# A change to a kernel

A Trainium2 kernel in Tile for eight cores. Each change is traced through the code before it is run; then its result is given, and at the end why.

## The inputs

From the reference program:

~~~python
D_MODEL = 1024
BATCH = 1
SEQ = 1024
DEPTH = 1
CONV_WIDTH = D_MODEL // 2
CONV_K = 3
N_HEADS = 4
HEAD_DIM = D_MODEL // 16
V_DIM = 2 * HEAD_DIM
ATTN_WIDTH = N_HEADS * V_DIM
N_BRANCH = 2
D_FF = 4 * D_MODEL
Q_BLOCK = 128
EPS = 1e-6
IN_WIDTH = 3 * CONV_WIDTH + 3 * ATTN_WIDTH + N_BRANCH * D_MODEL
kernel_name = "hybrid_shortconv_diffattn_alibi_encoder"
_drawn_inputs = setup_float32
def setup_float32(seed: int = 0) -> dict:
    key = jax.random.key(0)
    ks = jax.random.split(key, 12)
    f32 = jnp.float32
    n = lambda k, shp: jax.random.normal(k, shp, dtype=f32)
    return {
        "x": n(ks[0], (BATCH, SEQ, D_MODEL)),
        "w_in": n(ks[1], (DEPTH, D_MODEL, IN_WIDTH)) * D_MODEL ** -0.5,
        "b_gate": 0.01 * n(ks[2], (DEPTH, N_BRANCH, D_MODEL)),
        "conv_w": n(ks[3], (DEPTH, CONV_K, CONV_WIDTH)) * CONV_K ** -0.5,
        "w_conv_out": n(ks[4], (DEPTH, CONV_WIDTH, D_MODEL)) * CONV_WIDTH ** -0.5,
        "lambda_qk": 0.1 * n(ks[5], (DEPTH, 4, HEAD_DIM)),
        "subln_g": 1.0 + 0.02 * n(ks[6], (DEPTH, V_DIM)),
        "w_attn_out": n(ks[7], (DEPTH, ATTN_WIDTH, D_MODEL)) * ATTN_WIDTH ** -0.5,
        "w_o": n(ks[8], (DEPTH, D_MODEL, D_MODEL)) * D_MODEL ** -0.5,
        "norm_g": 1.0 + 0.02 * n(ks[9], (DEPTH, 4, D_MODEL)),
        "w_ff1": n(ks[10], (DEPTH, D_MODEL, D_FF)) * D_MODEL ** -0.5,
        "w_ff2": n(ks[11], (DEPTH, D_FF, D_MODEL)) * D_FF ** -0.5,
    }
def setup_float32(seed=0):
    import zlib
    import numpy as np
    out = dict(_drawn_inputs(seed))
    spreads = {}
    factors = {'b_gate': 8.0, 'subln_g': 5.575}
    for name, (base, spread) in spreads.items():
        noise = np.random.default_rng([zlib.crc32(name.encode()), seed]).standard_normal(out[name].shape)
        drawn = base * np.exp(spread * noise) if base else spread * noise
        out[name] = __import__('jax').numpy.asarray(drawn.astype(out[name].dtype))
    for name, factor in factors.items():
        out[name] = (out[name] * factor).astype(out[name].dtype)
    return out
def setup_inputs():
    return {k: jnp.asarray(v).astype(jnp.bfloat16) for k, v in setup_float32(0).items()}
~~~

## The kernel

This version passes the check below.

~~~python
import numpy as np
import ml_dtypes
import concourse.bass as bass
from concourse import mybir
from concourse.replica_groups import (
    CoreAddress,
    get_dma_mask_from_physical,
    logical_to_physical_core_id,
)
BF = mybir.dt.bfloat16
F32 = mybir.dt.float32
AF = mybir.ActivationFunctionType
ALU = mybir.AluOpType
AX = mybir.AxisListType
DEPTH = 4
GROUPS = [list(range(8))]
NH = 4
EPS = 1e-6
def input_shard_spec():
    return {}
def _tables():
    bf = ml_dtypes.bfloat16
    ident = np.eye(128, dtype=np.float32).astype(bf)
    qaug = np.zeros((33, 1024), np.float32)
    kaug = np.zeros((NH, 33, 1024), np.float32)
    kaug[:, 32, :] = 1.0
    dd = np.zeros((NH, 128, 128), np.float32)
    a = np.arange(128, dtype=np.float32)
    for r in range(8):
        sl = slice(r * 128, (r + 1) * 128)
        qaug[3 * r, sl] = 1.0
        qaug[3 * r + 1, sl] = 1.0
        qaug[3 * r + 2, sl] = a
    for h in range(NH):
        s = 2.0 ** (-8.0 * (h + 1) / NH)
        dd[h] = -s * np.abs(a[:, None] - a[None, :])
        for r in range(8):
            for kb in range(8):
                if r == kb:
                    continue
                sg = 1.0 if r > kb else -1.0
                sl = slice(kb * 128, (kb + 1) * 128)
                kaug[h, 3 * r, sl] = sg * s * a
                kaug[h, 3 * r + 1, sl] = sg * s * 128.0 * (kb - r)
                kaug[h, 3 * r + 2, sl] = -sg * s
    return ident, qaug.astype(bf), kaug.astype(bf), dd.astype(bf)
def kernel(tc, ins, outs):
    nc = tc.nc
    x, out = ins["x"][0], outs[0][0]
    w_in, b_gate, conv_w = ins["w_in"][0], ins["b_gate"][0], ins["conv_w"][0]
    w_co, lqk, subg = ins["w_conv_out"][0], ins["lambda_qk"][0], ins["subln_g"]
    w_ao, w_o, ng = ins["w_attn_out"][0], ins["w_o"][0], ins["norm_g"][0]
    w1, w2 = ins["w_ff1"][0], ins["w_ff2"][0]
    ident_np, qaug_np, kaug_np, dd_np = _tables()
    ident_d = nc.inline_tensor(ident_np, name="identtab")
    qaug_d = nc.inline_tensor(qaug_np, name="qaugtab")
    kaug_d = nc.inline_tensor(kaug_np.reshape(NH * 33, 1024), name="kaugtab")
    q_ = np.arange(128)
    pair_d = nc.inline_tensor((q_[:, None] % 64 == q_[None, :] % 64).astype(np.float32), name="pairtab")
    dd_d = nc.inline_tensor(dd_np.reshape(NH * 128, 128), name="ddtab")
    V, S, G, T, Y = nc.vector, nc.scalar, nc.gpsimd, nc.tensor, nc.sync
    ET = mybir.EngineType
    from contextlib import ExitStack
    with ExitStack() as st:
        cst = st.enter_context(tc.sbuf_pool(name="cst", bufs=1))
        big = st.enter_context(tc.sbuf_pool(name="big", bufs=1))
        wts = st.enter_context(tc.sbuf_pool(name="wts", bufs=1))
        act = st.enter_context(tc.sbuf_pool(name="act", bufs=1))
        wk = st.enter_context(tc.sbuf_pool(name="wk", bufs=2))
        pmm = st.enter_context(tc.psum_pool(name="pmm", bufs=5))
        ptr = st.enter_context(tc.psum_pool(name="ptr", bufs=3))
        def mmt(name="mm"):
            return pmm.tile([128, 512], F32, name=name, tag="mm")
        def trt(name="tr"):
            return ptr.tile([128, 1024], BF, name=name, tag="tr")
        def act_t(name="ac"):
            return ptr.tile([128, 512], F32, name=name, tag="tr")
        zr = act.tile([128, 4, 128], BF, name="zr")
        gr = [act.tile([128, 8, 128], BF, name=f"gr{n}") for n in range(2)]
        orv = act.tile([128, 8, 128], BF, name="orv")
        uT = [big.tile([128, 4, 8, 128], BF, name=f"uT{h}", tag=f"b{2 + h}") for h in range(2)]
        ccm = tc.collective(
            replica_groups=GROUPS, shared_outs=[zr[:], gr[0][:], gr[1][:], orv[:], uT[1][:]], sems=5)
        cc = ccm.__enter__()
        st.enter_context(tc.manual_schedule(engines={ET.PE, ET.SP, ET.Activation, ET.DVE, ET.Pool}))
        xr = big.tile([128, 4, 1024], BF, name="xr", tag="b0")
        xown = big.tile([128, 1024], BF, name="xown", tag="b1")
        uown = act.tile([128, 8, 128], BF, name="uown", tag="t4")
        def load_x(i):
            if i < 4:
                Y.dma_start(out=xr[:, i, :], in_=x[i * 128:(i + 1) * 128, :])
            else:
                Y.dma_start(out=xown[:], in_=x[bass.ds((pid & 3) * 128 + 512, 128), :])
        load_x(0)
        pid = Y.partition_id()
        head = pid // 2
        win = wts.tile([128, 8, 704], BF, name="win", tag="win")
        w_in_v = w_in.rearrange("(t p) c -> p t c", p=128)
        bases = {0: 1536, 64: 2048, 256: 512, 320: 0, 384: 1024}
        def load_w(c0, dma=Y.dma_start):
            dma(out=win[:, :, c0:c0 + 64], in_=w_in_v[:, :, bass.ds(pid * 64 + bases[c0], 64)])
        def load_wg(n, dma=Y.dma_start):
            dma(out=win[:, :, 448 + n * 128:576 + n * 128],
                in_=w_in_v[:, :, bass.ds(pid * 128 + 3072 + n * 1024, 128)])
        g0 = cst.tile([128, 8], BF, name="g0")
        ident = cst.tile([128, 128], BF, name="ident")
        S.dma_start(out=ident[:], in_=ident_d[:, :])
        g0r = cst.tile([8, 128], BF, name="g0r")
        S.dma_start(out=g0r[:], in_=ng[0, :].rearrange("(t p) -> t p", p=128))
        load_x(4)
        load_x(1)
        load_w(0)
        load_w(64)
        load_x(2)
        load_x(3)
        Y.dma_start(out=win[:, :, 128:256], in_=w_in_v[:, :, bass.ds(head * 128 + 2560, 128)])
        kT = act.tile([128, 1024], BF, name="kT", tag="t2")
        qT = act.tile([128, 1024], BF, name="qT", tag="t1")
        Y.dma_start(out=qT[64:97, :], in_=qaug_d[:, :])
        Y.dma_start(out=kT[64:97, :], in_=kaug_d[bass.ds(head * 33, 33), :])
        ddt = cst.tile([128, 128], BF, name="ddt")
        Y.dma_start(out=ddt[:], in_=dd_d[bass.ds(head * 128, 128), :])
        bgb = cst.tile([128, 2], BF, name="bgb")
        cwb = cst.tile([128, 3], BF, name="cwb")
        lqb = cst.tile([128, 4, 64], BF, name="lqb")
        sgb = cst.tile([128, 1], BF, name="sgb")
        xo = act.tile([128, 1024], BF, name="xo")
        pairt = cst.tile([128, 128], F32, name="pairt")
        gb3 = cst.tile([128, 512], BF, name="gb3")
        gb = [cst.tile([128, 1024], BF, name=f"gb{gi}") for gi in (1, 2)]
        wco = wts.tile([128, 4, 1024], BF, name="wco")
        wao = wts.tile([128, 4, 1024], BF, name="wao")
        wo = wts.tile([128, 8, 1024], BF, name="wo", tag="wo")
        w1t = [wts.tile([128, 8, 512], BF, name=f"w1_{c}", tag=f"w1_{c}") for c in range(8)]
        wcov = w_co.rearrange("(r t q) c -> t r q c", t=4, q=16)
        waov = w_ao.rearrange("(t p) c -> p t c", p=128)
        wov = w_o.rearrange("(t p) c -> p t c", p=128)
        w1v = w1.rearrange("(t p) c -> p t c", p=128)
        w2v = w2.rearrange("(t p) c -> p t c", p=128)
        flight = []
        def paced(out, in_):
            d = Y.dma_start(out=out, in_=in_)
            if len(flight) >= DEPTH:
                tc.add_manual_dep(d.ins, flight[-DEPTH].ins.name,
                                  mybir.DependencyInfo(mybir.DependencyClass.Sync,
                                                       mybir.DependencyReason.DATA), reason="pace")
            flight.append(d)
        half = cst.tile([128, 1], F32, name="half")
        V.memset(half[:], -0.5)
        inner = act.tile([128, 514], BF, name="inner", tag="t9")
        hcs = act.tile([128, 512], BF, name="hcs")
        V.memset(hcs[:], 0.0)
        warm0 = mmt("warm0")
        for t in range(11):
            T.matmul(warm0[:], hcs[:, 0:128], hcs[:], start=True, stop=True)
        V.memset(inner[0:64, 0:1], 0.0)
        V.memset(inner[64:128, 513:514], 0.0)
        vt = act.tile([128, 8, 130], BF, name="vt", tag="t7")
        V.memset(vt[:, :, 128:130], 1.0)
        def rstd_of(ms_, n, name):
            r = wk.tile([128, n], F32, name=name, tag="rstr", bufs=4)
            t = wk.tile([128, n], F32, name=name + "t", tag="rst")
            G.tensor_scalar(t[:], ms_, EPS, None, ALU.add)
            G.tensor_tensor(r[:], t[:], half[:].broadcast_to([128, n]), ALU.pow)
            return r
        g0f = cst.tile([128, 8], F32, name="g0f")
        def fold(c0, n, ks=range(8)):
            for kt in ks:
                V.tensor_scalar(win[:, kt, c0:c0 + n], win[:, kt, c0:c0 + n], g0f[:, kt:kt + 1], None, ALU.mult)
        sqj = act.tile([128, 1024], BF, name="sqj")
        def x_tile(i):
            return xr[:, i, :] if i < 4 else xown[:]
        def x_stat(i):
            ssq = wk.tile([128, 1], F32, name="ssq", tag="ssq", bufs=4)
            S.activation(sqj[:], x_tile(i), AF.Square, scale=1.0 / 32, accum_out=ssq[:])
            return rstd_of(ssq[:], 1, "rx")
        def x_scale(i, r):
            V.tensor_scalar(x_tile(i), x_tile(i), r[:], None, ALU.mult)
        def x_tr(i):
            xt = x_tile(i)
            p = trt()
            for kt in range(8):
                T.transpose(p[:, kt * 128:(kt + 1) * 128], xt[:, kt * 128:(kt + 1) * 128], ident[:])
            return p
        def x_evac(i, p):
            dst = (uT[0][:, i] if i < 4 else uown[:]).rearrange("p k r -> p (k r)")
            if i in (2, 3):
                return S.activation(dst, p[:], AF.Copy)
            return V.tensor_copy(dst, p[:])
        def proj_mm(p, c0, hf, ts=slice(0, 4), ks=range(8)):
            for kt in ks:
                T.matmul(p[:, ts.start * 128:ts.stop * 128].rearrange("p (j r) -> p j r", r=128),
                         win[:, kt, c0:c0 + 128], uT[hf][:, ts, kt, :], start=(kt == 0), stop=(kt == 7))
        def qk_evac(p, hf):
            sl = slice(hf * 512, (hf + 1) * 512)
            S.activation(qT[0:64, sl], p[0:64, :], AF.Copy, scale=0.125)
            V.tensor_copy(kT[0:64, sl], p[64:128, :])
        def v_mm(p, i):
            hf, t = divmod(i, 4)
            for kt in range(8):
                m = T.matmul(p[:, t * 128:(t + 1) * 128], uT[hf][:, t, kt, :],
                             win[:, kt, 128:256], start=(kt == 0), stop=(kt == 7))
            return m
        def v_evac(p, hf):
            S.activation(vt[:, hf * 4:(hf + 1) * 4, 0:128], p[:].rearrange("p (t c) -> p t c", t=4), AF.Copy)
        def conv_mm(p, c0, ks=range(8)):
            for kt in ks:
                for hf in range(2):
                    T.matmul(p[hf * 64:(hf + 1) * 64, :].rearrange("p (j r) -> p j r", r=128),
                             win[:, kt, c0:c0 + 64], uT[hf][:, :, kt, :],
                             start=(kt == 0), stop=(kt == 7))
        gT = [act.tile([128, 8, 128], BF, name=f"gT{n}") for n in range(2)]
        bgs = cst.tile([128, 2], F32, name="bgs")
        def gate_evac(p, n, hf):
            S.activation(gT[n][:, hf * 4:(hf + 1) * 4, :].rearrange("p a b -> p (a b)"), p[:],
                         AF.Tanh, scale=0.5, bias=bgs[:, n:n + 1])
        def gate_mm(p, n, hf, ks=range(8)):
            return proj_mm(p, 448 + n * 128, hf, ks=ks)
        pq = [mmt(f"pq{hf}") for hf in range(2)]
        pv_ = [mmt(f"pv{hf}") for hf in range(2)]
        rs = {}
        def fold_pool(c0, n, ks=slice(0, 8)):
            m = ks.stop - ks.start
            G.tensor_tensor(win[:, ks, c0:c0 + n], win[:, ks, c0:c0 + n],
                            g0[:, ks].unsqueeze(2).broadcast_to([128, m, n]), ALU.mult)
        def member(arm, r):
            return logical_to_physical_core_id(arm.logical - arm.logical % 8 + r, arm.node_id_4)
        tr = {}
        for i in (0, 4, 1):
            rs[i] = x_stat(i)
        pg0 = trt("g0t")
        T.transpose(pg0[:, 0:8], g0r[:], ident[0:8, 0:8])
        V.tensor_copy(g0[:], pg0[:, 0:8])
        V.tensor_copy(g0f[:], g0[:])
        x_scale(0, rs[0])
        tr[0] = x_tr(0)
        x_evac(0, tr[0])
        x_scale(4, rs[4])
        tr[4] = x_tr(4)
        fold_pool(0, 64)
        x_scale(1, rs[1])
        sent = x_evac(4, tr[4])
        tr[1] = x_tr(1)
        for arm in tc.SwitchCoreId([ET.Pool], n=128):
            me = arm.logical % 8
            peers = [me // 4 * 4 + j for j in range(4)]
            total = 0
            for r in peers:
                peer = member(arm, r)
                to = CoreAddress.from_physical(peer)
                cc.remote_dma(uT[1][:, me % 4], uown[:], remote_sem=cc.sems[4], pid=to.pnc, routing_id=to.rid,
                              dma_engine_mask=get_dma_mask_from_physical(arm.pa.phys, peer))
                total += bin(get_dma_mask_from_physical(peer, arm.pa.phys)).count("1")
            cc.wait_inc(cc.sems[4], total, acquire=[uT[1][:]])
        fold(64, 64)
        x_evac(1, tr[1])
        for i in (2, 3):
            rs[i] = x_stat(i)
        fold_pool(128, 128, slice(4, 8))
        proj_mm(pq[0], 0, 0, slice(0, 1))
        x_scale(2, rs[2])
        tr[2] = x_tr(2)
        x_evac(2, tr[2])
        proj_mm(pq[0], 0, 0, slice(1, 2))
        x_scale(3, rs[3])
        tr[3] = x_tr(3)
        x_evac(3, tr[3])
        fold(128, 128, range(4))
        v_mm(pv_[0], 0)
        proj_mm(pq[0], 0, 0, slice(2, 3))
        v_mm(pv_[0], 1)
        proj_mm(pq[0], 0, 0, slice(3, 4))
        v_mm(pv_[0], 2)
        qk_evac(pq[0], 0)
        v_mm(pv_[0], 3)
        v_evac(pv_[0], 0)
        proj_mm(pq[1], 0, 1)
        qk_evac(pq[1], 1)
        for i in range(4, 8):
            v_mm(pv_[1], i)
        v_evac(pv_[1], 1)
        flight.extend([sent] * DEPTH)
        for c0 in (320, 384, 256):
            load_w(c0, paced)
        load_wg(0, paced)
        Y.dma_start(out=bgb[:], in_=b_gate[:, bass.ds(pid * 128, 128)].rearrange("n p -> p n"))
        for hf in range(2):
            Y.dma_start(out=cwb[hf * 64:(hf + 1) * 64, :],
                        in_=conv_w[:, bass.ds(pid * 64, 64)].rearrange("n p -> p n"))
        load_wg(1, paced)
        Y.dma_start(out=lqb[:].rearrange("p a b -> p (a b)"),
                    in_=lqk.flatten().unsqueeze(0).broadcast_to([128, 256]))
        Y.dma_start(out=sgb[:], in_=subg.rearrange("o p -> p o"))
        fold_pool(320, 128)
        fold_pool(256, 64)
        fold_pool(448, 128)
        fold_pool(576, 128)
        V.tensor_scalar(bgs[:], bgb[:], 0.5, None, ALU.mult)
        cws = cst.tile([128, 3], F32, name="cws")
        V.tensor_copy(cws[:], cwb[:])
        w2t = [None] * 8
        def load_w2(c):
            if c < 6:
                t = big.tile([128, 4, 1024], BF, name=f"w2_{c}", tag=f"b{c}")
            else:
                t = wts.tile([128, 4, 1024], BF, name=f"w2_{c}", tag=f"w1_{c - 6}")
            w2t[c] = t
            for k in range(4):
                paced(t[:, k, :], w2v[:, c * 4 + k, :])
        pT = [big.tile([128, 8, 512], BF, name=f"pT{hf}", tag=f"b{4 + hf}") for hf in range(2)]
        for gi in (1, 2):
            paced(gb[gi - 1][:], ng[gi, :].unsqueeze(0).broadcast_to([128, 1024]))
        Y.dma_start(out=pairt[:], in_=pair_d[:, :])
        for n in range(2):
            Y.dma_start(out=gb3[n * 64:(n + 1) * 64, :],
                        in_=ng[3, n * 512:(n + 1) * 512].unsqueeze(0).broadcast_to([64, 512]))
        paced(xo[:], x[bass.ds(pid * 128, 128), :])
        for t in range(4):
            paced(wco[:, t, :], wcov[t])
        for t in range(4):
            paced(wao[:, t, :], waov[:, t, :])
        for t in range(8):
            paced(wo[:, t, :], wov[:, t, :])
        for c in range(8):
            for k in range(4):
                paced(w1t[c][:, 2 * k:2 * k + 2, :], w1v[:, 2 * k:2 * k + 2, c * 512:(c + 1) * 512])
        load_w2(0)
        load_w2(1)
        mx = act.tile([128, 8, 2], F32, name="mx")
        mneg = act.tile([128, 8], BF, name="mneg")
        def s1(qb):
            for kh in range(2):
                p = mmt("s1")
                inb = (qb // 4 == kh)
                mm = T.matmul(p[:], qT[0:88, qb * 128:(qb + 1) * 128], kT[0:88, kh * 512:(kh + 1) * 512],
                              start=True, stop=not inb)
                if inb:
                    c = (qb % 4) * 128
                    mm = T.matmul(p[:, c:c + 128], ident[:], ddt[:], start=False, stop=True)
                V.reduce_max(mx[:, qb, kh:kh + 1], p[:], axis=AX.X)
            return mm
        def mrow(hf):
            sl = slice(hf * 4, hf * 4 + 4)
            V.tensor_reduce(mneg[:, sl], mx[:, sl, :], AX.X, ALU.max, negate=True)
            p = mmt("mr")
            for t in range(4):
                qb = hf * 4 + t
                T.matmul(p[:, t * 128:(t + 1) * 128], mneg[:, qb:qb + 1].broadcast_to([128, 128]),
                         ident[:], start=True, stop=True)
            S.activation(qT[96:97, hf * 512:hf * 512 + 256], p[96:97, 0:256], AF.Copy)
            V.tensor_copy(qT[96:97, hf * 512 + 256:(hf + 1) * 512], p[96:97, 256:512])
        def s2(hf, kbs):
            for kb in kbs:
                p = mmt("s2")
                inb = (kb // 4 == hf)
                mm = T.matmul(p[:], kT[0:97, kb * 128:(kb + 1) * 128], qT[0:97, hf * 512:(hf + 1) * 512],
                              start=True, stop=not inb)
                if inb:
                    c = (kb % 4) * 128
                    mm = T.matmul(p[:, c:c + 128], ident[:], ddt[:], start=False, stop=True)
                S.activation(pT[hf][:, kb, :], p[:], AF.Exp)
            return mm
        osend = act.tile([128, 8, 128], BF, name="osend")
        def pv(qb):
            hf, t = divmod(qb, 4)
            po = act_t("po")
            for kb in range(8):
                mm = T.matmul(po[:, 0:130], pT[hf][:, kb, t * 128:(t + 1) * 128], vt[:, kb, :],
                              start=(kb == 0), stop=(kb == 7))
            rl = wk.tile([128, 1], F32, name="rl", tag="rl")
            V.reciprocal(rl[:], po[:, 128:129])
            V.tensor_scalar(osend[:, qb, :], po[:, 0:128], rl[:], None, ALU.mult)
            return mm
        g12 = act.tile([128, 1024], BF, name="g12", tag="t6")
        xg2 = act.tile([128, 1024], BF, name="xg2")
        G.tensor_scalar(gb[0][:], gb[0][:], 0.5, None, ALU.mult)
        G.tensor_tensor(g12[:], gb[0][:], gb[1][:], ALU.mult)
        G.tensor_tensor(xg2[:], xo[:], gb[1][:], ALU.mult)
        s1(0)
        s1(1)
        ph = mmt("ph")
        conv_mm(ph, 320, range(0, 4))
        s1(2)
        conv_mm(ph, 320, range(4, 8))
        S.activation(hcs[:], ph[:], AF.Copy)
        s1(3)
        ph = mmt("ph")
        conv_mm(ph, 384, range(0, 4))
        s1(4)
        conv_mm(ph, 384, range(4, 8))
        mrow(0)
        s1(5)
        V.tensor_tensor(inner[:, 1:513], hcs[:], ph[:], ALU.mult)
        V.tensor_copy(inner[0:64, 513:514], inner[64:128, 1:2])
        V.tensor_copy(inner[64:128, 0:1], inner[0:64, 512:513])
        s2(0, range(0, 2))
        pb = mmt("pb")
        conv_mm(pb, 256, range(0, 4))
        s1(6)
        s2(0, range(2, 4))
        conv_mm(pb, 256, range(4, 8))
        bcs = act.tile([128, 512], BF, name="bcs", tag="t3")
        S.activation(bcs[:], pb[:], AF.Copy)
        s1(7)
        s2(0, range(4, 8))
        pg = mmt("pg")
        gate_mm(pg, 0, 0)
        gate_evac(pg, 0, 0)
        mrow(1)
        cv = [act.tile([128, 512], F32, name=f"cv{i}", tag=f"hb{i}") for i in range(2)]
        zT = act.tile([64, 8, 128], BF, name="zT", tag="t8")
        G.tensor_scalar(cv[0][:], inner[:, 0:512], cws[:, 0:1], None, ALU.mult)
        for t in range(1, 3):
            G.tensor_scalar(cv[1][:], inner[:, t:t + 512], cws[:, t:t + 1], None, ALU.mult)
            G.tensor_tensor(cv[0][:], cv[0][:], cv[1][:], ALU.add)
        for hf in range(2):
            sl = slice(hf * 64, (hf + 1) * 64)
            G.tensor_tensor(zT[:, hf * 4:(hf + 1) * 4, :].rearrange("p a b -> p (a b)"), cv[0][sl, :], bcs[sl, :],
                            ALU.mult)
        inc = cc.remote_dma_broadcast_einops(zr[:], zT[:].rearrange("p s f -> p (s f)"),
                                             remote_sem=cc.sems[0],
                                             rearrange="R (t q) (S f) -> S (R q) t f", sizes={"t": 4, "q": 16})
        cc.wait_inc(cc.sems[0], inc, acquire=[zr[:]])
        pv(0)
        pv(1)
        s2(1, range(0, 2))
        pv(2)
        s2(1, range(2, 4))
        pv(3)
        sgs = cst.tile([128, 1], F32, name="sgs")
        V.tensor_scalar(sgs[:], sgb[:], 0.8, None, ALU.mult)
        lp = cst.tile([128, 2, 64], F32, name="lp")
        V.tensor_tensor(lp[:], lqb[:, 0::2, :], lqb[:, 1::2, :], ALU.mult)
        ls = cst.tile([128, 2], F32, name="ls")
        V.reduce_sum(ls[:], lp[:], axis=AX.X)
        le = cst.tile([128, 2], F32, name="le")
        S.activation(le[:], ls[:], AF.Exp)
        neglam = cst.tile([128, 1], F32, name="neglam")
        V.scalar_tensor_tensor(neglam[:], le[:, 1:2], -0.2, le[:, 0:1], ALU.add, ALU.subtract)
        s2(1, range(4, 6))
        s2(1, range(6, 8))
        pg = mmt("pg")
        gate_mm(pg, 0, 1)
        gate_evac(pg, 0, 1)
        inc = cc.remote_dma_broadcast_einops(gr[0][:], gT[0][:], remote_sem=cc.sems[1],
                                             rearrange="R p S f -> S p R f")
        cc.wait_inc(cc.sems[1], inc, acquire=[gr[0][:]])
        for qb in range(4, 8):
            pv(qb)
        inc = cc.remote_dma_broadcast_einops(orv[:], osend[:], remote_sem=cc.sems[3],
                                             rearrange="R p S f -> S p R f")
        cc.wait_inc(cc.sems[3], inc, acquire=[orv[:]])
        for hf in range(2):
            pg = mmt("pg")
            gate_mm(pg, 1, hf)
            gate_evac(pg, 1, hf)
        pyc = [mmt(f"yc{hh}") for hh in range(2)]
        def y_conv(hh):
            for c4 in range(4):
                c = hh * 4 + c4
                for t in range(4):
                    T.matmul(pyc[hh][:, c4 * 128:(c4 + 1) * 128], wco[:, t, c * 128:(c + 1) * 128], zr[:, t, :],
                             start=(t == 0), stop=(t == 3))
        y_conv(0)
        for c in range(2, 6):
            load_w2(c)
        ovw = orv[:].rearrange("p (h j) f -> p h j f", j=2)
        oc = act.tile([128, 4, 128], BF, name="oc")
        V.scalar_tensor_tensor(oc[:], ovw[:, :, 1, :], neglam[:], ovw[:, :, 0, :], ALU.mult, ALU.add)
        osq = act.tile([128, 4, 128], BF, name="osq")
        oss = act.tile([128, 4], F32, name="oss")
        for h in range(4):
            V.scalar_tensor_tensor(osq[:, h, :], oc[:, h, :], 1.0 / 128, oc[:, h, :], ALU.mult, ALU.mult,
                                   accum_out=oss[:, h:h + 1])
        orr = rstd_of(oss[:], 4, "orr")
        inc = cc.remote_dma_broadcast_einops(gr[1][:], gT[1][:], remote_sem=cc.sems[2],
                                             rearrange="R p S f -> S p R f")
        cc.wait_inc(cc.sems[2], inc, acquire=[gr[1][:]])
        ccm.__exit__(None, None, None)
        y_conv(1)
        pt = trt("ot")
        for h in range(4):
            V.tensor_scalar(oc[:, h, :], oc[:, h, :], orr[:, h:h + 1], None, ALU.mult)
            T.transpose(pt[:, h * 128:(h + 1) * 128], oc[:, h, :], ident[:])
        oT = act.tile([128, 4, 128], BF, name="oT")
        V.tensor_scalar(oT[:].rearrange("p a b -> p (a b)"), pt[:, 0:512], sgs[:], None, ALU.mult)
        mg0 = act.tile([128, 8, 128], BF, name="mg0", tag="t8")
        for hh in range(2):
            V.scalar_tensor_tensor(mg0[:, hh * 4:(hh + 1) * 4, :], gr[0][:, hh * 4:(hh + 1) * 4, :], 1.0,
                                   pyc[hh][:].rearrange("p (c f) -> p c f", c=4), ALU.add, ALU.mult)
        mg1 = act.tile([128, 8, 128], BF, name="mg1", tag="t1")
        mg = act.tile([128, 8, 128], BF, name="mg", tag="t2")
        for hh in range(2):
            p = mmt("ya")
            for c4 in range(4):
                c = hh * 4 + c4
                for t in range(4):
                    T.matmul(p[:, c4 * 128:(c4 + 1) * 128], wao[:, t, c * 128:(c + 1) * 128], oT[:, t, :],
                             start=(t == 0), stop=(t == 3))
            sl = slice(hh * 4, (hh + 1) * 4)
            V.scalar_tensor_tensor(mg1[:, sl, :], gr[1][:, sl, :], 1.0,
                                   p[:].rearrange("p (c f) -> p c f", c=4), ALU.add, ALU.mult)
            V.tensor_tensor(mg[:, sl, :], mg0[:, sl, :], mg1[:, sl, :], ALU.add)
        cols = [(0, 512), (512, 384), (896, 128)]
        mp = [act_t("mp0"), act_t("mp1"), mmt("mp2")]
        for t in range(4):
            for n in (0, 1):
                a, w = cols[n]
                T.matmul(mp[n][:, 0:w], mg[:, t, :], wo[:, t, a:a + w], start=(t == 0), stop=False)
        for n in range(3):
            a, w = cols[n]
            for t in range(4 if n < 2 else 0, 8):
                T.matmul(mp[n][:, 0:w], mg[:, t, :], wo[:, t, a:a + w], start=(t == 0), stop=(t == 7))
        hp = [mmt("hp0"), mmt("hp1")]
        for n in range(2):
            for c in range(4):
                T.matmul(hp[n][:, c * 128:(c + 1) * 128], xg2[:, (n * 4 + c) * 128:(n * 4 + c + 1) * 128], ident[:],
                         start=(c == 0), stop=False)
        warm = mmt("warm")
        for t in range(5):
            T.matmul(warm[:], ident[:], wo[:, t, 0:512], start=True, stop=True)
        ms = act.tile([128, 4], F32, name="ms")
        V.memset(ms[:, 3:4], EPS)
        msum = act.tile([128, 1], F32, name="msum")
        m12 = act.tile([128, 1024], BF, name="m12", tag="t3")
        for n in range(3):
            a, w = cols[n]
            S.activation(sqj[:, 0:w], mp[n][:, 0:w], AF.Square, scale=0.5 / 32, accum_out=ms[:, n:n + 1])
            if n == 2:
                V.reduce_sum(msum[:], ms[:], axis=AX.X)
            V.tensor_tensor(m12[:, a:a + w], mp[n][:, 0:w], g12[:, a:a + w], ALU.mult)
        mr = act.tile([128, 1], F32, name="mr")
        G.tensor_tensor(mr[:], msum[:], half[:], ALU.pow)
        hb = [act.tile([128, 512], F32, name=f"hb{g}", tag=f"hb{g}") for g in range(2)]
        hss = act.tile([128, 2], F32, name="hss")
        hT = act.tile([128, 8, 128], BF, name="hT", tag="t4")
        dg = act.tile([128, 128], BF, name="dg")
        V.tensor_scalar(dg[:], ident[:], mr[:], None, ALU.mult)
        for n in range(2):
            for c in range(4):
                T.matmul(hp[n][:, c * 128:(c + 1) * 128], m12[:, (n * 4 + c) * 128:(n * 4 + c + 1) * 128], dg[:],
                         start=False, stop=(c == 3))
        S.activation(hT[:, 4:8, :].rearrange("p a b -> p (a b)"), hp[1][:], AF.Copy)
        V.tensor_copy(hT[:, 0:4, :].rearrange("p a b -> p (a b)"), hp[0][:])
        for g in range(2):
            for n in range(3):
                a, w = cols[n]
                i, b = (0, a) if n == 0 else (1, a - 512)
                dst = hb[g][i * 64:(i + 1) * 64, b:b + w]
                src = slice(g * 64, (g + 1) * 64)
                V.scalar_tensor_tensor(dst, mp[n][src, 0:w], mr[src, :], gb[0][src, a:a + w], ALU.mult, ALU.mult)
                V.tensor_tensor(dst, dst, xo[src, a:a + w], ALU.add)
            S.activation(sqj[:, 0:512], hb[g][:], AF.Square, accum_out=hss[:, g:g + 1])
        aT = wts.tile([128, 32, 128], BF, name="aT", tag="win")
        for c in range(8):
            p = mmt("f1")
            for f in range(4):
                for kt in range(8):
                    T.matmul(p[:, f * 128:(f + 1) * 128], w1t[c][:, kt, f * 128:(f + 1) * 128], hT[:, kt, :],
                             start=(kt == 0), stop=(kt == 7))
            if c == 4:
                ph = act_t("hs")
                T.matmul(ph[:, 0:2], pairt[:], hss[:], start=True, stop=True)
                msh = act.tile([128, 2], F32, name="msh")
                V.tensor_scalar(msh[:], ph[:, 0:2], 1.0 / 1024, EPS, ALU.mult, ALU.add)
                em = act.tile([128, 2], F32, name="em")
                V.scalar_tensor_tensor(em[:], msh[:], EPS, msh[:], ALU.mult, ALU.mult)
            rl_ = wk.tile([128, 512], BF, name="relu", tag="relu")
            S.activation(rl_[:], p[:], AF.Relu)
            V.tensor_tensor(aT[:, c * 4:(c + 1) * 4, :].rearrange("p a b -> p (a b)"), rl_[:], rl_[:], ALU.mult)
        load_w2(6)
        load_w2(7)
        oall = wts.tile([128, 2, 8, 512], BF, name="oall", tag="wo")
        ob = act.tile([128, 2, 512], BF, name="ob", tag="t6")
        fs = act.tile([128, 2], F32, name="fs")
        ccm = tc.collective(replica_groups=GROUPS, shared_outs=[oall[:]], sems=2)
        cc = ccm.__enter__()
        outv = out.rearrange("(r g q) (n c) -> g n q r c", g=2, q=64, n=2)
        def ff2(fp, g, ts):
            for t in ts:
                for n in range(2):
                    T.matmul(fp[n * 64:(n + 1) * 64, :], aT[:, t, g * 64:(g + 1) * 64],
                             w2t[t // 4][:, t % 4, n * 512:(n + 1) * 512], start=(t == 0), stop=(t == 31))
        fps = [mmt(f"fp{g}") for g in range(2)]
        ff2(fps[0], 0, range(16))
        ff2(fps[1], 1, range(16))
        ff2(fps[0], 0, range(16, 32))
        ff2(fps[1], 1, range(16, 22))
        for g in range(2):
            fp = fps[g]
            S.activation(sqj[:, 0:512], fp[:], AF.Square, accum_out=fs[:, g:g + 1])
            fg = act.tile([128, 512], F32, name=f"fg{g}", tag=f"t{1 + g}")
            V.tensor_tensor(fg[:], fp[:], gb3[:], ALU.mult)
            pf = act_t("fst")
            T.matmul(pf[:, 0:1], pairt[:], fs[:, g:g + 1], start=True, stop=True)
            if g == 0:
                ff2(fps[1], 1, range(22, 32))
            fr0 = act.tile([128, 1], F32, name=f"fr0{g}")
            V.tensor_scalar(fr0[:], pf[:, 0:1], 1.0 / 1024, em[:, g:g + 1], ALU.mult, ALU.add)
            fr = act.tile([128, 1], F32, name=f"fr{g}")
            G.tensor_tensor(fr[:], fr0[:], half[:], ALU.pow)
            V.scalar_tensor_tensor(ob[:, g, :], fg[:], fr[:], hb[g][:], ALU.mult, ALU.add)
            for arm in tc.SwitchCoreId([ET.Pool], n=128):
                me = arm.logical % 8
                if me:
                    peer = logical_to_physical_core_id(arm.logical - me, arm.node_id_4)
                    to = CoreAddress.from_physical(peer)
                    mask = get_dma_mask_from_physical(arm.pa.phys, peer)
                    cc.remote_dma(oall[:, g, me, :], ob[:, g, :], remote_sem=cc.sems[g],
                                  pid=to.pnc, routing_id=to.rid, dma_engine_mask=mask)
                else:
                    cc.wait_entry_barrier(synchronizes=[oall[:, g]])
                    total = 0
                    for r in range(1, 8):
                        src = logical_to_physical_core_id(arm.logical + r, arm.node_id_4)
                        total += bin(get_dma_mask_from_physical(src, arm.pa.phys)).count("1")
                    cc.wait_inc(cc.sems[g], total, acquire=[oall[:, g]])
            with tc.If(pid == 0):
                for n in range(2):
                    Y.dma_start(out=outv[g, n, :, 0, :], in_=ob[n * 64:(n + 1) * 64, g, :])
                for n in range(2):
                    Y.dma_start(out=outv[g, n, :, 1:8, :], in_=oall[n * 64:(n + 1) * 64, g, 1:8, :])
        ccm.__exit__(None, None, None)
~~~

## The check

Each version is built for the chip and then run in the instruction-level simulator with its race detector on. The run must end, and the outputs must be finite and agree with the reference within bounds. A version can fail by a data race, a semaphore race, a deadlock, NaN or inf, wrong values, a read of memory that it has not written, or a refusal by the build. The simulator fills memory that was never written with NaN and refuses most reads of bytes that still belong to an earlier tile. Tile gives a tile its slot at its first write; tiles of one tag take their slots in the order in which the code first writes them, while other ready work may be reordered; a deadlock over slots is found when the kernel is built.

## Change 1, to the kernel above

~~~diff
--- before.py
+++ after.py
@@ -78,9 +78,11 @@
         zr = act.tile([128, 4, 128], BF, name="zr")
         gr = [act.tile([128, 8, 128], BF, name=f"gr{n}") for n in range(2)]
         orv = act.tile([128, 8, 128], BF, name="orv")
-        uT = [big.tile([128, 4, 8, 128], BF, name=f"uT{h}", tag=f"b{2 + h}") for h in range(2)]
+        uT = big.tile([128, 8, 8, 128], BF, name="uT", tag="uT")
+        vt = act.tile([128, 8, 130], BF, name="vt")
         ccm = tc.collective(
-            replica_groups=GROUPS, shared_outs=[zr[:], gr[0][:], gr[1][:], orv[:], uT[1][:]], sems=5)
+            replica_groups=GROUPS,
+            shared_outs=[zr[:], gr[0][:], gr[1][:], orv[:], uT[:, 4:8], vt[:]], sems=6)
         cc = ccm.__enter__()
         st.enter_context(tc.manual_schedule(engines={ET.PE, ET.SP, ET.Activation, ET.DVE, ET.Pool}))
         xr = big.tile([128, 4, 1024], BF, name="xr", tag="b0")
@@ -91,9 +93,10 @@
                 Y.dma_start(out=xr[:, i, :], in_=x[i * 128:(i + 1) * 128, :])
             else:
                 Y.dma_start(out=xown[:], in_=x[bass.ds((pid & 3) * 128 + 512, 128), :])
-        load_x(0)
+        S.dma_start(out=xr[:, 0, :], in_=x[0:128, :])
         pid = Y.partition_id()
         head = pid // 2
+        member_pe = T.partition_id() & 1
         win = wts.tile([128, 8, 704], BF, name="win", tag="win")
         w_in_v = w_in.rearrange("(t p) c -> p t c", p=128)
         bases = {0: 1536, 64: 2048, 256: 512, 320: 0, 384: 1024}
@@ -113,14 +116,12 @@
         load_w(64)
         load_x(2)
         load_x(3)
-        Y.dma_start(out=win[:, :, 128:256], in_=w_in_v[:, :, bass.ds(head * 128 + 2560, 128)])
+        bgb = cst.tile([128, 2], BF, name="bgb")
+        Y.dma_start(out=bgb[:], in_=b_gate[:, bass.ds(pid * 128, 128)].rearrange("n p -> p n"))
+        load_wg(0)
         kT = act.tile([128, 1024], BF, name="kT", tag="t2")
         qT = act.tile([128, 1024], BF, name="qT", tag="t1")
-        Y.dma_start(out=qT[64:97, :], in_=qaug_d[:, :])
-        Y.dma_start(out=kT[64:97, :], in_=kaug_d[bass.ds(head * 33, 33), :])
         ddt = cst.tile([128, 128], BF, name="ddt")
-        Y.dma_start(out=ddt[:], in_=dd_d[bass.ds(head * 128, 128), :])
-        bgb = cst.tile([128, 2], BF, name="bgb")
         cwb = cst.tile([128, 3], BF, name="cwb")
         lqb = cst.tile([128, 4, 64], BF, name="lqb")
         sgb = cst.tile([128, 1], BF, name="sgb")
@@ -151,22 +152,20 @@
         hcs = act.tile([128, 512], BF, name="hcs")
         V.memset(hcs[:], 0.0)
         warm0 = mmt("warm0")
-        for t in range(11):
-            T.matmul(warm0[:], hcs[:, 0:128], hcs[:], start=True, stop=True)
+        def warm_up(n):
+            for t in range(n):
+                T.matmul(warm0[:], hcs[:, 0:128], hcs[:], start=True, stop=True)
+        warm_up(7)
         V.memset(inner[0:64, 0:1], 0.0)
         V.memset(inner[64:128, 513:514], 0.0)
-        vt = act.tile([128, 8, 130], BF, name="vt", tag="t7")
-        V.memset(vt[:, :, 128:130], 1.0)
+        vown = act.tile([128, 4, 130], BF, name="vown", tag="t3")
+        V.memset(vown[:, :, 128:130], 1.0)
         def rstd_of(ms_, n, name):
             r = wk.tile([128, n], F32, name=name, tag="rstr", bufs=4)
             t = wk.tile([128, n], F32, name=name + "t", tag="rst")
             G.tensor_scalar(t[:], ms_, EPS, None, ALU.add)
             G.tensor_tensor(r[:], t[:], half[:].broadcast_to([128, n]), ALU.pow)
             return r
-        g0f = cst.tile([128, 8], F32, name="g0f")
-        def fold(c0, n, ks=range(8)):
-            for kt in ks:
-                V.tensor_scalar(win[:, kt, c0:c0 + n], win[:, kt, c0:c0 + n], g0f[:, kt:kt + 1], None, ALU.mult)
         sqj = act.tile([128, 1024], BF, name="sqj")
         def x_tile(i):
             return xr[:, i, :] if i < 4 else xown[:]
@@ -182,108 +181,105 @@
             for kt in range(8):
                 T.transpose(p[:, kt * 128:(kt + 1) * 128], xt[:, kt * 128:(kt + 1) * 128], ident[:])
             return p
-        def x_evac(i, p):
-            dst = (uT[0][:, i] if i < 4 else uown[:]).rearrange("p k r -> p (k r)")
-            if i in (2, 3):
-                return S.activation(dst, p[:], AF.Copy)
-            return V.tensor_copy(dst, p[:])
+        def x_evac(i, p, ks=slice(0, 8)):
+            dst = (uT[:, i] if i < 4 else uown[:])[:, ks]
+            n = ks.stop - ks.start
+            return V.tensor_tensor(dst, p[:].rearrange("p (k r) -> p k r", k=8)[:, ks],
+                                   g0[:, ks].unsqueeze(2).broadcast_to([128, n, 128]), ALU.mult)
         def proj_mm(p, c0, hf, ts=slice(0, 4), ks=range(8)):
             for kt in ks:
                 T.matmul(p[:, ts.start * 128:ts.stop * 128].rearrange("p (j r) -> p j r", r=128),
-                         win[:, kt, c0:c0 + 128], uT[hf][:, ts, kt, :], start=(kt == 0), stop=(kt == 7))
+                         win[:, kt, c0:c0 + 128], uT[:, hf * 4 + ts.start:hf * 4 + ts.stop, kt, :],
+                         start=(kt == 0), stop=(kt == 7))
         def qk_evac(p, hf):
             sl = slice(hf * 512, (hf + 1) * 512)
             S.activation(qT[0:64, sl], p[0:64, :], AF.Copy, scale=0.125)
             V.tensor_copy(kT[0:64, sl], p[64:128, :])
-        def v_mm(p, i):
-            hf, t = divmod(i, 4)
+        def v_mm(p, t):
             for kt in range(8):
-                m = T.matmul(p[:, t * 128:(t + 1) * 128], uT[hf][:, t, kt, :],
-                             win[:, kt, 128:256], start=(kt == 0), stop=(kt == 7))
-            return m
-        def v_evac(p, hf):
-            S.activation(vt[:, hf * 4:(hf + 1) * 4, 0:128], p[:].rearrange("p (t c) -> p t c", t=4), AF.Copy)
+                T.matmul(p[:, t * 128:(t + 1) * 128],
+                         uT[:, bass.ds(member_pe * 4 + t, 1), kt, :].rearrange("p o r -> p (o r)"),
+                         win[:, kt, 128:256], start=(kt == 0), stop=(kt == 7))
         def conv_mm(p, c0, ks=range(8)):
             for kt in ks:
                 for hf in range(2):
                     T.matmul(p[hf * 64:(hf + 1) * 64, :].rearrange("p (j r) -> p j r", r=128),
-                             win[:, kt, c0:c0 + 64], uT[hf][:, :, kt, :],
+                             win[:, kt, c0:c0 + 64], uT[:, hf * 4:(hf + 1) * 4, kt, :],
                              start=(kt == 0), stop=(kt == 7))
         gT = [act.tile([128, 8, 128], BF, name=f"gT{n}") for n in range(2)]
         bgs = cst.tile([128, 2], F32, name="bgs")
         def gate_evac(p, n, hf):
             S.activation(gT[n][:, hf * 4:(hf + 1) * 4, :].rearrange("p a b -> p (a b)"), p[:],
                          AF.Tanh, scale=0.5, bias=bgs[:, n:n + 1])
-        def gate_mm(p, n, hf, ks=range(8)):
-            return proj_mm(p, 448 + n * 128, hf, ks=ks)
+        def gate_mm(p, n, hf, ts=slice(0, 4)):
+            return proj_mm(p, 448 + n * 128, hf, ts)
         pq = [mmt(f"pq{hf}") for hf in range(2)]
-        pv_ = [mmt(f"pv{hf}") for hf in range(2)]
-        rs = {}
-        def fold_pool(c0, n, ks=slice(0, 8)):
-            m = ks.stop - ks.start
-            G.tensor_tensor(win[:, ks, c0:c0 + n], win[:, ks, c0:c0 + n],
-                            g0[:, ks].unsqueeze(2).broadcast_to([128, m, n]), ALU.mult)
         def member(arm, r):
             return logical_to_physical_core_id(arm.logical - arm.logical % 8 + r, arm.node_id_4)
-        tr = {}
+        def p2p(src, dst, sem, size, acquire):
+            for arm in tc.SwitchCoreId([ET.Pool], n=128):
+                me = arm.logical % 8
+                base = me // size * size
+                total = 0
+                for i in range(1, size + 1):
+                    peer = member(arm, base + (me + i) % size)
+                    to = CoreAddress.from_physical(peer)
+                    cc.remote_dma(dst(me % size), src, remote_sem=sem, pid=to.pnc, routing_id=to.rid,
+                                  dma_engine_mask=get_dma_mask_from_physical(arm.pa.phys, peer))
+                    total += bin(get_dma_mask_from_physical(peer, arm.pa.phys)).count("1")
+                cc.wait_inc(sem, total, acquire=[acquire])
+        rs, tr = {}, {}
         for i in (0, 4, 1):
             rs[i] = x_stat(i)
         pg0 = trt("g0t")
         T.transpose(pg0[:, 0:8], g0r[:], ident[0:8, 0:8])
+        warm_up(3)
         V.tensor_copy(g0[:], pg0[:, 0:8])
-        V.tensor_copy(g0f[:], g0[:])
         x_scale(0, rs[0])
         tr[0] = x_tr(0)
-        x_evac(0, tr[0])
+        warm_up(2)
         x_scale(4, rs[4])
         tr[4] = x_tr(4)
-        fold_pool(0, 64)
-        x_scale(1, rs[1])
-        sent = x_evac(4, tr[4])
-        tr[1] = x_tr(1)
-        for arm in tc.SwitchCoreId([ET.Pool], n=128):
-            me = arm.logical % 8
-            peers = [me // 4 * 4 + j for j in range(4)]
-            total = 0
-            for r in peers:
-                peer = member(arm, r)
-                to = CoreAddress.from_physical(peer)
-                cc.remote_dma(uT[1][:, me % 4], uown[:], remote_sem=cc.sems[4], pid=to.pnc, routing_id=to.rid,
-                              dma_engine_mask=get_dma_mask_from_physical(arm.pa.phys, peer))
-                total += bin(get_dma_mask_from_physical(peer, arm.pa.phys)).count("1")
-            cc.wait_inc(cc.sems[4], total, acquire=[uT[1][:]])
-        fold(64, 64)
-        x_evac(1, tr[1])
+        x_evac(0, tr[0], slice(0, 4))
+        x_evac(4, tr[4])
+        p2p(uown[:], lambda m: uT[:, 4 + m], cc.sems[4], 4, uT[:, 4:8])
         for i in (2, 3):
             rs[i] = x_stat(i)
-        fold_pool(128, 128, slice(4, 8))
+        sent = x_evac(0, tr[0], slice(4, 8))
+        x_scale(1, rs[1])
+        tr[1] = x_tr(1)
+        x_evac(1, tr[1])
+        x_scale(2, rs[2])
         proj_mm(pq[0], 0, 0, slice(0, 1))
-        x_scale(2, rs[2])
         tr[2] = x_tr(2)
         x_evac(2, tr[2])
+        x_scale(3, rs[3])
         proj_mm(pq[0], 0, 0, slice(1, 2))
-        x_scale(3, rs[3])
         tr[3] = x_tr(3)
         x_evac(3, tr[3])
-        fold(128, 128, range(4))
-        v_mm(pv_[0], 0)
+        V.tensor_scalar(bgs[:], bgb[:], 0.5, None, ALU.mult)
         proj_mm(pq[0], 0, 0, slice(2, 3))
-        v_mm(pv_[0], 1)
+        pg = mmt("pg")
+        for t in range(3):
+            gate_mm(pg, 0, 0, slice(t, t + 1))
         proj_mm(pq[0], 0, 0, slice(3, 4))
-        v_mm(pv_[0], 2)
         qk_evac(pq[0], 0)
-        v_mm(pv_[0], 3)
-        v_evac(pv_[0], 0)
+        gate_mm(pg, 0, 0, slice(3, 4))
+        gate_evac(pg, 0, 0)
         proj_mm(pq[1], 0, 1)
         qk_evac(pq[1], 1)
-        for i in range(4, 8):
-            v_mm(pv_[1], i)
-        v_evac(pv_[1], 1)
+        pv_ = mmt("pv")
+        for t in range(4):
+            v_mm(pv_, t)
+        S.activation(vown[:, :, 0:128], pv_[:].rearrange("p (t c) -> p t c", t=4), AF.Copy)
+        p2p(vown[:], lambda m: vt[:, m * 4:(m + 1) * 4, :], cc.sems[5], 2, vt[:])
         flight.extend([sent] * DEPTH)
+        paced(qT[64:97, :], qaug_d[:, :])
+        paced(kT[64:97, :], kaug_d[bass.ds(head * 33, 33), :])
+        paced(ddt[:], dd_d[bass.ds(head * 128, 128), :])
+        paced(win[:, :, 128:256], w_in_v[:, :, bass.ds(head * 128 + 2560, 128)])
         for c0 in (320, 384, 256):
             load_w(c0, paced)
-        load_wg(0, paced)
-        Y.dma_start(out=bgb[:], in_=b_gate[:, bass.ds(pid * 128, 128)].rearrange("n p -> p n"))
         for hf in range(2):
             Y.dma_start(out=cwb[hf * 64:(hf + 1) * 64, :],
                         in_=conv_w[:, bass.ds(pid * 64, 64)].rearrange("n p -> p n"))
@@ -291,16 +287,17 @@
         Y.dma_start(out=lqb[:].rearrange("p a b -> p (a b)"),
                     in_=lqk.flatten().unsqueeze(0).broadcast_to([128, 256]))
         Y.dma_start(out=sgb[:], in_=subg.rearrange("o p -> p o"))
-        fold_pool(320, 128)
-        fold_pool(256, 64)
-        fold_pool(448, 128)
-        fold_pool(576, 128)
-        V.tensor_scalar(bgs[:], bgb[:], 0.5, None, ALU.mult)
         cws = cst.tile([128, 3], F32, name="cws")
         V.tensor_copy(cws[:], cwb[:])
         w2t = [None] * 8
         def load_w2(c):
-            if c < 6:
+            if c == 2:
+                t = big.tile([128, 8, 1024], BF, name="w2_2", tag="uT")
+                w2t[3] = t[:, 4:8]
+                t = t[:, 0:4]
+            elif c == 3:
+                t = w2t[3]
+            elif c < 6:
                 t = big.tile([128, 4, 1024], BF, name=f"w2_{c}", tag=f"b{c}")
             else:
                 t = wts.tile([128, 4, 1024], BF, name=f"w2_{c}", tag=f"w1_{c - 6}")
@@ -403,9 +400,6 @@
         S.activation(bcs[:], pb[:], AF.Copy)
         s1(7)
         s2(0, range(4, 8))
-        pg = mmt("pg")
-        gate_mm(pg, 0, 0)
-        gate_evac(pg, 0, 0)
         mrow(1)
         cv = [act.tile([128, 512], F32, name=f"cv{i}", tag=f"hb{i}") for i in range(2)]
         zT = act.tile([64, 8, 128], BF, name="zT", tag="t8")
~~~

### Trace

**Step 1. Hunks in order.**
- `uT` becomes one `[128, 8, 8, 128]` tile with its own tag. `vt` moves up and joins `shared_outs`; `sems=6`.
- The load of x tile 0 moves to the Activation queue. `member_pe` is a new PE register value.
- The early load of `win[:, :, 128:256]` goes. `bgb` and `load_wg(0)` move up. The loads of `qT`/`kT` rows 64:97 and `ddt` go from here.
- `warm_up` splits the warm matmuls 7/3/2. `vown` (tag `t3`) replaces the local ones column. `g0f` and `fold` go.
- `x_evac` multiplies by `g0`. `proj_mm`, `conv_mm` and `v_mm` index the merged `uT`; `v_evac` goes.
- `fold_pool` goes and `p2p` arrives. The first phase is reordered: gate 0 half 0 early, four `v_mm` calls per core, and an exchange on `sems[5]`.
- After it come paced loads of the `qT`/`kT` rows, `ddt` and `win[:, :, 128:256]`. The later folds and the `bgs` line go.
- `load_w2` takes chunks 2 and 3 from tag `uT`. The late gate 0 half 0 block goes.

**Step 2. Merged uT and space.** `uT` holds 8·8·128·2 = 16384 bytes per partition, and the two old tiles held 8192 each, so the sum is the same. `w2_2` is `[128, 8, 1024]`, also 16384 bytes, in the same slot. Tags `b2` and `b3` have no other user left, since `pT` and `load_w2(4)`/`(5)` use `b4` and `b5`. `vown` takes 4·130·2 = 1040 bytes in `t3`, where `m12` already needs 2048. `vt` keeps 2080 bytes under another tag. No growth of note.

**Step 3. Scaling by g0.** Is any operand now unscaled or scaled twice? The gain used to sit in the weight rows. Now `x_evac` multiplies `p[:]` viewed as `(k r)` by `g0[:, ks]` per `kt`, for `uT[:, 0:4]` and for `uown`, which feeds `uT[:, 4:8]`. All folds are deleted, including those for 320, 256, 448 and 576. Each projection is scaled once. One input is in PSUM and the other in SBUF, which VectorE allows: the Trainium skill's PSUM page permits at most one tensor input from PSUM. `g0` is copied from `pg0` before the first `x_evac`.

**Step 4. PSUM slots.** Tag `tr` has three slots: `pg0`, `tr[0]`, `tr[4]`. `tr[1]` needs `pg0`'s slot, free after the copy to `g0`. `tr[2]` and `tr[3]` take the slots of `tr[4]` and `tr[0]`; the last reader of `tr[0]` is `x_evac(0, tr[0], slice(4, 8))`, which stands before `x_scale(1, ...)` on VectorE and waits on nothing later. `tr[4]` is already evacuated by then. Tag `mm` has five: `warm0`, `pq[0]`, `pg`, `pq[1]`, `pv`. That fits with none recycled, and no cycle appears.

**Step 5. Interleaved groups.** `gate_mm` for t = 0, 1, 2 runs eight matmuls to `stop` in columns t·128 onward; t = 3 comes after `qk_evac(pq[0], 0)`. Each group closes before the next opens in that bank. A later `first_mm` clears bits, not data, so finished columns survive. `pq[0]` and `pg` are different banks.

**Step 6. Early gate operands.** Who writes `win[:, :, 448:576]` before the first `gate_mm`? `load_wg(0)`, in the early load list: column 448 + 0·128, width 128. `bgb` is loaded just above it, and `bgs` is computed before `gate_evac`. `proj_mm(pq, 0, ...)` reads columns 0:128, written by `load_w(0)` and `load_w(64)`. These close.

**Step 7. The v operand.** The same question for `v_mm`, which reads `win[:, kt, 128:256]` as the moving operand. The writers of `win` printed before it are:
- `load_w(0)`: columns 0:64.
- `load_w(64)`: columns 64:128.
- `load_wg(0)`: columns 448:576.

The old writer, `Y.dma_start(out=win[:, :, 128:256], ...)`, is removed at the early place. The only other one is `paced(win[:, :, 128:256], w_in_v[...])`, which stands after `for t in range(4): v_mm(pv_, t)`, after the copy into `vown` and after the second `p2p`. First trip: t = 0, kt = 0 reads `win[:, 0, 128:256]`, with no earlier write. Middle trip: t = 2, kt = 4, the same. Last: t = 3, kt = 7, the same.

Could the load still land first? Dependencies are recorded in the order the code issues the accesses, so here the DMA is a write after a read: it must follow the matmuls. Nor could an earlier tile have left values there: `win` is the first user of its tag, and `aT` follows at the end. All 32 matmuls therefore read bytes that nothing has written, on every core.

**Step 8. The other late loads.** Are the `qT`/`kT` rows and `ddt` too late as well? Rows 64:97 are first read by `s1(0)` (rows 0:88), and `ddt` by the in-block matmul of `s1`; both stand after the paced loads. `mrow` rewrites row 96 afterwards. These close, so `win` 128:256 is alone in its order.

**Step 9. The exchanges.** For size 4, core 5 has base 4 and `me % 4` = 1; its peers are 6, 7, 4, 5, writing `uT[:, 5]` on each. The wait total counts each sender's mask. For size 2, core 5 pairs with 4 and shares head 2; member 1 computes row blocks 4 to 7 by `member_pe * 4 + t` and sends into `vt[:, 4:8, :]`, ones columns included. The sources and destinations have 1040 bytes per partition each. The semaphores differ, 4 and 5. `bcs` reuses `t3` only after `vown`'s send is done, by the tile release. For t = 3 the register index reaches at most 7, inside the tile of 8.

**Step 10. The w2 chunks.** `load_w2(2)` allocates the merged tile, stores `t[:, 4:8]` for chunk 3 and uses `t[:, 0:4]`. `load_w2(3)` picks the stored half up. Both come after the last gate matmuls that read `uT`, so the slot frees.

**Step 11. Weighing.** The dynamic PE operand in `v_mm` is a lesser build doubt; its partition dimension stays dim 0 and its shape reduces to `[128, 128]`. The certain fault is step 7: the v projection consumes `win[:, :, 128:256]` before its only load, on every schedule. The filler is NaN, which would spread through `vown`, `vt` and `pv`, but the unwritten read comes before any of that. The forecast is a failure by a read of never-written memory, with NaN as the second way it could be named.

Verdict before the run: it reads memory that it has not written, or goes out of bounds (chance of passing: 3 in 100).

### Result

The version read memory that it had not written, or went out of bounds.

~~~text
concourse.bass_interp.WorkerFailure: Worker process crashed during simulation: 3 (exit code 1), 5 (exit code 1), 7 (exit code 1), 8 (exit code 1)
Worker 3 raised RuntimeError: Attempt to read data for sbuf tensor win_134 (id: 15) accessed memory that's uninitialized
(The other workers' errors are in this exception's `raised`, and on stderr.)
~~~

## Trying a fix

Step 7 found it: the message's `win_134` is the tile `win`, whose columns 128:256 the `v_mm` calls read before their only load. A repair must supply that load ahead of them, unpaced because `flight` is still unfilled; the early list after `load_wg(0)` does so.

~~~diff
--- before.py
+++ after.py
@@ -120,4 +120,5 @@
         Y.dma_start(out=bgb[:], in_=b_gate[:, bass.ds(pid * 128, 128)].rearrange("n p -> p n"))
         load_wg(0)
+        Y.dma_start(out=win[:, :, 128:256], in_=w_in_v[:, :, bass.ds(head * 128 + 2560, 128)])
         kT = act.tile([128, 1024], BF, name="kT", tag="t2")
         qT = act.tile([128, 1024], BF, name="qT", tag="t1")
@@ -278,5 +279,4 @@
         paced(kT[64:97, :], kaug_d[bass.ds(head * 33, 33), :])
         paced(ddt[:], dd_d[bass.ds(head * 128, 128), :])
-        paced(win[:, :, 128:256], w_in_v[:, :, bass.ds(head * 128 + 2560, 128)])
         for c0 in (320, 384, 256):
             load_w(c0, paced)
~~~

The load now precedes every `v_mm`, so the matmuls wait for it as a read after a write. Its columns 128:256 overlap no other load, it needs no new space, and `head` is already set. The pace list loses one entry, which orders nothing needed for values. What the first stop may have hidden is the register-indexed slice of `uT`, the pair exchange into `vt`, and the sliced `shared_outs`; the counts and slots there close. Chance of passing: 88 in 100.

The patched version passed the check.

The patched version passed, so the order of this load against `v_mm` was the fault and the forecast's leftover risks did not show; it was not run on a chip. The patch cures the fault. It gives up the change's pacing of this one load behind `sent`: at the early place neither `paced` nor `flight` is defined yet, so `flight` is not merely unfilled there. Another place is just ahead of the `v_mm` loop, with `flight.extend([sent] * DEPTH)` moved up with it.

## Why change 1 failed

Tile records dependencies in the order in which the code makes the accesses. A load written after its reader is a write that waits for the read, so no schedule could bring it in first. In the kernel before the change, the early `Y.dma_start(out=win[:, :, 128:256], ...)` protected these columns.

By the code a chip would be harmed too (not run): v would be computed from whatever SBUF held there, giving wrong values.

The trace in hindsight. Step 7 decided it, by listing the writers of `win` before the first `v_mm` and finding none for columns 128:256.

Step 9 recounts for core 5: 5 // 2 is 2, 5 & 1 is 1, and 1·4 + 3 is 7, so it stands. The byte sums 16384, 2080 and 1040 also recount.

The doubt in step 11 about the register index in `v_mm` is settled: the build accepted it, and the patched version keeps it and passed.

To carry over. When a change moves a group of loads later or a consumer earlier, list for each slice of a tile that several loads fill which load precedes its first read in code order; a load written after the read becomes a write that waits for it.
